# A change to a kernel

A Trainium2 kernel in raw Bass. Each change is traced through the code before it is run; then its result is given, and at the end why.

## The inputs

From the reference program:

~~~python
D_MODEL = 1024
BATCH = 1
SEQ = 512
DEPTH = 1
N_META = 16
EPS = 1e-6
NEG = -1e30
M_HEADS = 8
M_DQK = 64
M_DV = 128
M_CHUNK = 64
A_HEADS = 8
A_NOPE = 128
A_ROPE = 64
A_DV = 128
Q_LORA = 256
KV_LORA = 128
ROPE_THETA = 10000.0
Q_BLOCK = 128
N_EXPERTS = 32
TOP_K = 4
D_FF = 1024
SWIGLU_ALPHA = 1.702
SWIGLU_LIMIT = 7.0
MOE_BLOCK = 128
IN_SIZES = (M_HEADS * M_DQK, M_HEADS * M_DQK, M_HEADS * M_DV, M_HEADS * M_DV,
            2 * M_HEADS, 2 * M_HEADS, Q_LORA, KV_LORA, A_ROPE, 2 * D_MODEL)
D_IN = sum(IN_SIZES)
IN_OFFSETS = tuple(int(s) for s in np.cumsum(IN_SIZES)[:-1])
kernel_name = 'hybrid_mlstm_mla_moe_encoder'
_drawn_inputs = setup_inputs
def setup_inputs(seed: int = 0) -> dict:
    key = jax.random.key(seed)
    ks = jax.random.split(key, 22)
    f32 = jnp.float32
    def nrm(k, shape, scale):
        return jax.random.normal(k, shape, f32) * scale
    def gain(k, shape):
        return 1.0 + 0.02 * jax.random.normal(k, shape, f32)
    f_bias = jnp.linspace(3.0, 6.0, M_HEADS, dtype=f32)[None, None, :]
    return {
        'x': nrm(ks[0], (BATCH, SEQ, D_MODEL), 1.0),
        'meta_tokens': nrm(ks[1], (N_META, D_MODEL), 1.0),
        'norm_mix': gain(ks[2], (DEPTH, D_MODEL)),
        'w_in': nrm(ks[3], (DEPTH, D_MODEL, D_IN), D_MODEL ** -0.5),
        'm_b_i': nrm(ks[4], (DEPTH, 2, M_HEADS), 0.1),
        'm_b_f': f_bias + nrm(ks[5], (DEPTH, 2, M_HEADS), 0.1),
        'm_norm': gain(ks[6], (DEPTH, M_HEADS, M_DV)),
        'w_m_proj': nrm(ks[7], (DEPTH, M_HEADS * M_DV, D_MODEL), (M_HEADS * M_DV) ** -0.5),
        'a_w_uq': nrm(ks[8], (DEPTH, Q_LORA, A_HEADS, A_NOPE + A_ROPE), Q_LORA ** -0.5),
        'a_w_ukv': nrm(ks[9], (DEPTH, KV_LORA, A_HEADS, A_NOPE + A_DV), KV_LORA ** -0.5),
        'a_norm_q': gain(ks[10], (DEPTH, Q_LORA)),
        'a_norm_kv': gain(ks[11], (DEPTH, KV_LORA)),
        'w_a_proj': nrm(ks[12], (DEPTH, A_HEADS * A_DV, D_MODEL), (A_HEADS * A_DV) ** -0.5),
        'w_out': nrm(ks[13], (DEPTH, D_MODEL, D_MODEL), D_MODEL ** -0.5),
        'norm_ffn': gain(ks[14], (DEPTH, D_MODEL)),
        'w_router': nrm(ks[15], (DEPTH, D_MODEL, N_EXPERTS), D_MODEL ** -0.5),
        'b_router': nrm(ks[16], (DEPTH, N_EXPERTS), 0.01),
        'w1': nrm(ks[17], (DEPTH, N_EXPERTS, D_MODEL, 2 * D_FF), D_MODEL ** -0.5),
        'b1': nrm(ks[18], (DEPTH, N_EXPERTS, 2 * D_FF), 0.01),
        'w2': nrm(ks[19], (DEPTH, N_EXPERTS, D_FF, D_MODEL), D_FF ** -0.5),
        'b2': nrm(ks[20], (DEPTH, N_EXPERTS, D_MODEL), 0.01),
        'norm_final': gain(ks[21], (D_MODEL,)),
    }
def setup_inputs(seed=0):
    import zlib
    import numpy as np
    out = dict(_drawn_inputs(seed))
    spreads = {}
    factors = {'m_b_i': 22.425,
     'a_norm_q': 5.521,
     'a_norm_kv': 4.253,
     'b1': 21.918,
     'b2': 25.136,
     'norm_final': 7.527,
     'm_norm': 6.429,
     'norm_ffn': 2.782,
     'b_router': 3.472}
    for name, (base, spread) in spreads.items():
        noise = np.random.default_rng([zlib.crc32(name.encode()), seed]).standard_normal(out[name].shape)
        drawn = base * np.exp(spread * noise) if base else spread * noise
        out[name] = __import__('jax').numpy.asarray(drawn.astype(out[name].dtype))
    for name, factor in factors.items():
        out[name] = (out[name] * factor).astype(out[name].dtype)
    return out
~~~

## The kernel

This version passes the check below. Parts that the changes do not touch are left out, as marked.

~~~python
import numpy as np
from contextlib import ExitStack
import concourse.bass as bass
from concourse import mybir
F32 = mybir.dt.float32
BF16 = mybir.dt.bfloat16
I32 = mybir.dt.int32
ALU = mybir.AluOpType
ACT = mybir.ActivationFunctionType
AX = mybir.AxisListType
P = 128
D = 1024
KT = D // P
T = 512
META = 16
MT = T // P
TK = T + META
# ... lines 18 to 22 left out
E = 32
TOPK = 4
FF = 1024
BANK = 512
SLOT = 2048
SLOTS = 12
NEG = -1e30
EPS = 1e-6
# ... lines 31 to 33 left out
CAP = 96
TT = CAP // 32
QR = D // 4
# ... lines 37 to 42 left out
AT_H, AT_END = MT + 1, 2 * MT + 1
ACT_ML, DVE_ML, DVE_AT, DVE_MX = 24, 41, 30, 1
K_ID, K_ONE, K_MF, K_MB, K_US, K_IO, K_EPS, K_HALF, K_QTR, K_SEL, K_KNO, K_END = 0, 128, 256, 384, 512, 640, 672, 673, 674, 676, 708, 836
# ... lines 46 to 81 left out
class Steps:
    def __init__(self, eng, sem, start=0, per=None):
        self.eng, self.sem, self.start, self.per, self.n = eng, sem, start, per, 0
    def did(self, ins):
        ins.then_inc(self.sem, 1)
        self.n += 1
    def settle(self):
        self.eng.wait_ge(self.sem, self.start + self.n)
    def alone(self, ins):
        self.did(ins)
        self.settle()
    def end(self):
        assert self.per is None or self.per == self.n, (self.per, self.n)
        return self.n
# ... lines 96 to 102 left out
def build(ctx, nc, x, meta, norm_mix, w_in, m_b_i, m_b_f, m_norm, w_m_proj, w_uq, w_ukv, a_norm_q,
# ... lines 104 to 111 left out
    def view(t, at, *dims):
        n = 1
        for d in dims:
            n *= d
        v = t[:, at:at + n]
        if len(dims) == 2:
            v = v.rearrange("p (a b) -> p a b", a=dims[0])
        elif len(dims) == 3:
            v = v.rearrange("p (a b c) -> p a b c", a=dims[0], b=dims[1])
        return v
    ct = sb("ct", K_END)
    ident, ones = ct[:, K_ID:K_ID + P], ct[:, K_ONE:K_ONE + P]
    mask_f, mask_b = ct[:, K_MF:K_MF + P], ct[:, K_MB:K_MB + P]
    before = ct[:, K_US:K_US + P]
    expert_no = ct[:, K_IO:K_IO + E]
    choice_no = ct[:, K_KNO:K_KNO + TOPK * E].rearrange("p (k e) -> p k e", k=TOPK)
    eps_col, half_col = ct[:, K_EPS:K_EPS + 1], ct[:, K_HALF:K_HALF + 1]
    x_sb = sb("x_sb", MT * D)
    xs = view(x_sb, 0, MT, D)
    ring = sb("ring", SLOTS * SLOT)
# ... lines 132 to 157 left out
    ss, rstd = col(8), col(8)
# ... lines 159 to 168 left out
    PS = ctx.enter_context(nc.psum_tensor("PS", [P, 8, BANK], F32))
# ... lines 170 to 172 left out
    x_tile_in = [sem(f"x_tile_in{m}") for m in range(MT + 1)]
    pe_ut, un_ready, rstd_ready, ut_ready = map(sem, ("pe_ut", "un_ready", "rstd_ready", "ut_ready"))
    sumsq_x = sem("sumsq_x")
# ... lines 176 to 198 left out
    wo_in, pe_h, h_out = map(sem, ("wo_in", "pe_h", "h_out"))
# ... lines 200 to 208 left out
    idx_ov = ints[:, 176:179]
    tabs = sb("tabs", 2 * TT * E + 2 * TT + 2 * MT * TOPK + 2 * TT * E)
    tab = view(tabs, 0, TT, E, 2)
    tab_ov = view(tabs, 2 * TT * E, TT, 2)
    AT_TOKEN = 2 * TT * E + 2 * TT + 2 * MT * TOPK
    token_of, plane_of = view(tabs, AT_TOKEN, TT, E), view(tabs, AT_TOKEN + TT * E, TT, E)
# ... lines 215 to 221 left out
    gains_in, wr_in, b1f_in, b1_ready, b1_selected, xt_ready, xt_stored, pe_xt, xtT_ready, pe_lg = map(sem, (
        "gains_in", "wr_in", "b1f_in", "b1_ready", "b1_selected", "xt_ready", "xt_stored", "pe_xt", "xtT_ready", "pe_lg"))
    ex_in, ex_ready, sel_ready, pe_pos, pos_used, xtT0_ready, wrg_ready, rows_ready, table_ready, spare_in, placed, tab_in, idx4_ready = map(sem, (
        "ex_in", "ex_ready", "sel_ready", "pe_pos", "pos_used", "xtT0_ready", "wrg_ready", "rows_ready", "table_ready", "spare_in", "placed", "tab_in", "idx4_ready"))
    g_all_ready, pe_gT, gT_ready, pe_b2, sum_added = map(sem, ("g_all_ready", "pe_gT", "gT_ready", "pe_b2", "sum_added"))
    chunk_in = [sem(f"chunk_in{c}") for c in range(SLOTS)]
    xg_in, y_out = [[sem(f"{name}{n}") for n in range(2)] for name in ("xg_in", "y_out")]
    idx_ready, xgT_ready, w1_used, w2_used, pe_hid, hid_used = map(sem, (
        "idx_ready", "xgT_ready", "w1_used", "w2_used", "pe_hid", "hid_used"))
    g_ready, s_ready, act_ready, actT_ready, pe_y, y_ready = map(sem, (
        "g_ready", "s_ready", "act_ready", "actT_ready", "pe_y", "y_ready"))
    tabo_in, idx_ov_ready = sem("tabo_in"), sem("idx_ov_ready")
# ... lines 234 to 244 stand in the diff
        return n * SLOT
    HALF = TK // 2
    w_misc = view(hm_sb, 0, KT, C_MISC)
    w_if = view(ring, slot(3), KT, P)
    perm = view(ring, slot(3) + KT * P, 2, P)
    un = view(ring, slot(4), 2, D)
    junk = view(ring, slot(5), SLOT)
    meta_sb = view(ring, slot(6), D)
    root = view(ring, slot(7), SLOT)
# ... lines 254 to 263 left out
    DEC = 9 * T
# ... lines 265 to 268 left out
    def diagonal(hh, d):
        at = slot(3) + hh * DEC + d * 5 * T
# ... lines 271 to 283 left out
    prT = [view(ring, slot(5) + n * (MT + 1) * T, MT + 1, T) for n in range(2)]
    r_tmp = view(ring, slot(7) + 2 * T, 2, T)
    rope_q = view(ring, slot(8), 2, T)
    w_f = [[view(ring, slot(9 + p) + n * KT * P, KT, P) for n in range(2)] for p in range(2)]
    sg = view(ring, slot(11), 2, T)
    mix_tmp = view(ring, slot(11) + 2 * T, T)
    w_o = view(ring, slot(4), KT, D)
    xt_dram = dram("xt_dram", [T * 4, QR], F32)
    y_dram = dram("y_dram", [PLANES * T * 4, QR], F32)
    acc_dram = dram("acc_dram", [(T + SPARE) * 4, QR], F32)
    tab_dram = dram("tab_dram", [32 * NQ * E, 2], F32)
# ... lines 295 to 301 stand in the diff
    wuq = w_uq.rearrange("(k p) h n -> p k h n", p=P)
    wukv = w_ukv.rearrange("p h n -> p (h n)")
    wmp = w_m_proj.rearrange("(k p) n -> p k n", p=P)
# ... lines 305 to 307 left out
    gain_f, gain_l = view(at_sb, 0, D), view(at_sb, D, D)
    xt = view(hm_sb, 0, MT, D)
    xtT = [view(uT_sb, n * D, KT, P) for n in range(2)]
    sq_junk = view(uT_sb, KT * T - D, D)
# ... lines 312 to 321 left out
    token_no = view(uT_sb, 0, T)
    mine = [view(uT_sb, T + n * TT * T, TT, T) for n in range(2)]
    end_junk = view(mix_sb, 0, D)
    xg = [view(mix_sb, n * TT * QR, TT, QR) for n in range(2)]
    xgT = [view(mix_sb, (2 + n) * TT * QR, KT, CAP) for n in range(2)]
    act_sb = view(mix_sb, 4 * TT * QR, TT, QR)
    actT = view(hm_sb, 0, KT, CAP)
    y_sb = [view(hm_sb, (1 + n) * TT * QR, TT, QR) for n in range(2)]
    s_sb, g_sb = view(hm_sb, 3 * TT * QR, TT, QR), view(hm_sb, 4 * TT * QR, TT, QR)
    hid_sb = view(low_sb, 0, TT, 2 * QR)
    l_sb = hid_sb[:, :, QR:2 * QR]
    b1_row = view(low_sb, TT * 2 * QR, 2 * QR)
    b1_f = view(low_sb, 0, 2 * FF)
# ... lines 335 to 341 stand in the diff
    def bank(b):
        return PS[:, b, :]
    def group(pe, out, pairs):
# ... lines 345 to 353 left out
    def overflow(eng):
        eng.wait_ge(table_ready, 1)
        return eng.value_load(over_i[0:1, 2 * OVW:2 * OVW + 1], min_val=0, max_val=MAXOVER)
    block = ctx.enter_context(nc.Block())
    @block.sync
    def _(sp):
        def load_x(m):
            dst, src = (xs[:, m, :], x[m * P:(m + 1) * P, :]) if m < MT else (meta_sb[0:META, :], meta)
            sp.dma_start(dst, src).then_inc(x_tile_in[m], 16)
# ... lines 363 to 372 left out
        def load_ml(i, again):
            if again:
                sp.wait_ge(pe_k, i)
            sp.dma_start(wq_s, win[:, :, bass.ds(i * P + C_Q, P)]).then_inc(ml_w[0], 16)
            sp.dma_start(wk_s, win[:, :, bass.ds(i * P + C_K, P)]).then_inc(ml_w[0], 16)
            if again:
                sp.wait_ge(pe_v, i)
            sp.dma_start(wv_s, win[:, :, bass.ds(i * (2 * DV) + C_V, 2 * DV)]).then_inc(ml_w[1], 16)
            if again:
                sp.wait_ge(pe_o, i * 2)
            sp.dma_start(wo_s, win[:, :, bass.ds(i * (2 * DV) + C_O, 2 * DV)]).then_inc(ml_w[2], 16)
# ... lines 384 to 387 left out
        def load_at(i, again):
            if again:
                sp.wait_ge(pe_av2, i)
            for k in range(2):
                for c, w0, w in ((0, 0, NOPE), (2 * NOPE, NOPE, ROPE)):
                    sp.dma_start(w_q[:, k, c:c + 2 * w].rearrange("p (h n) -> p h n", h=2),
                                 wuq[:, k, bass.ds(i * 2, 2), w0:w0 + w]).then_inc(at_w, 16)
            sp.dma_start(w_kv, wukv[:, bass.ds(i * (2 * (NOPE + ADV)), 2 * (NOPE + ADV))]).then_inc(at_w, 16)
        def load_gates(par, n, src, at, j):
            sp.dma_start(w_f[par][n], src[:, :, bass.ds(j * P + at, P)]).then_inc(gx_w[2 * par + n], 16)
# ... lines 398 to 417 left out
        with sp.Fori(1, KT // 2) as i:
            for par in range(2):
                for n in range(2):
                    sp.wait_ge(pe_g, i * 4 + (4 * PAIRS + 2 * par + n - 3))
                    passed(sp)
                    load_gates(par, n, (win, wap)[n], (C_G + D, 0)[n], i * 2 + par)
        sp.wait_ge(mix_ready, 2 * KT + 1)
        sp.dma_start(gain_f, norm_ffn.partition_broadcast(P)).then_inc(gains_in, 16)
        sp.dma_start(gain_l, norm_final.partition_broadcast(P)).then_inc(gains_in, 16)
# ... lines 427 to 434 stand in the diff
                if k < KT - 1:
                    sp.wait_ge(w1_used, i * (KT - 1) + (k + 2 - KT))
                else:
                    sp.wait_ge(pe_hid, i)
                load_w1(k, e)
        def load_down(i, e):
            for c in range(4):
                if c < 3:
                    sp.wait_ge(w2_used, i * 3 + (c - 2))
                else:
                    sp.wait_ge(pe_y, i)
                load_w2(c, e)
        for k in range(KT):
            load_w1(k, 0)
        def store_xt(m):
            sp.wait_ge(xt_ready, m + 1)
            sp.dma_start(xt_rows[m * P:(m + 1) * P, :], xt[:, m, :]).then_inc(xt_stored, 16)
        for m in range(MT - 1):
            store_xt(m)
            if m == 1:
                sp.wait_ge(placed, 16 * 2 * TOPK)
# ... lines 456 to 459 left out
        sp.wait_ge(placed, 16 * MT * TOPK)
        for j in range(2):
            sp.dma_start(tab[32 * j:32 * j + 32].rearrange("p q e v -> p (q e v)"),
                         tab_by[:, 0:TT].rearrange("p q e v -> p (q e v)")).then_inc(tab_in, 16)
        for c in range(4):
            load_w2(c, 0)
        load_up(1, 1)
# ... lines 467 to 478 stand in the diff
            with sp.Fori(0, over) as n:
                sp.wait_ge(y_out[0], n * 48 + (24 * E - 48))
                expert = sp.value_load(over_i[0:1, bass.ds(n, 1)], min_val=0, max_val=E - 1)
                first = sp.value_load(over_i[0:1, bass.ds(n + OVW, 1)], min_val=0, max_val=NQ - TT)
                for j in range(4):
                    sp.dma_start(tab_ov[32 * j:32 * j + 32], tab_by[:, bass.ds(first, TT), bass.ds(expert, 1), :].rearrange("p q e v -> p q (e v)")).then_inc(tabo_in, 16)
                load_up(n + E, expert)
                load_down(n + E, expert)
# ... lines 487 to 500 stand in the diff
        st = Steps(pool, pool_steps)
        with nc.allow_non_contiguous_dma(reason="small vectors turned to columns"):
            pool.dma_start(g_q, a_norm_q.rearrange("(k p) -> p k", p=P)).then_inc(small_in, 16)
# ... lines 504 to 511 left out
        for n, m in enumerate(ORDER):
            r = P if m < MT else META
            pool.wait_ge(sumsq_x, n + 1)
            st.alone(nc.gpsimd.tensor_scalar(rstd[0:r, m:m + 1], ss[0:r, m:m + 1], 1.0 / D, EPS, ALU.mult, ALU.add))
            nc.gpsimd.tensor_tensor(rstd[0:r, m:m + 1], rstd[0:r, m:m + 1], half_col[0:r, :], ALU.pow).then_inc(rstd_ready, 1)
        by = "p k (n c) -> p k n c"
# ... lines 518 to 525 left out
        def clear_plane(k):
            pool.dma_start(y_by[:, bass.ds(k, 1), :, :].rearrange("p k m n -> p (k m) n"),
                           zeros.unsqueeze(1).broadcast_to([P, MT, D])).then_inc(spare_zeroed, 16)
# ... lines 529 to 535 left out
        def norms(i):
            st = Steps(pool, pool_steps, i * 2 + base, 2)
            for hh in range(2):
                for d in range(2):
                    src = m_dram[bass.ds(i * 2 + (32 * d + hh), 1), :]
                    pool.dma_start(m_bc[:, hh, d, :], src.partition_broadcast(P)).then_inc(ml_m, 16)
            clear_plane(i)
            for hh in range(2):
# ... lines 544 to 546 left out
                nc.gpsimd.tensor_tensor(hrs[:, hh, :], hrs[:, hh, :], half_bc, ALU.pow).then_inc(hrs_ready, 1)
# ... lines 548 to 553 left out
        st = Steps(pool, pool_steps, base_p)
        pool.dma_start(pair.rearrange("p m k v -> p (m k v)"), c_pair).then_inc(wr_in, 16)
        pool.dma_start(w_r, w_router.rearrange("(k p) n -> p k n", p=P)).then_inc(wr_in, 16)
        pool.dma_start(b_r, b_router.partition_broadcast(P)).then_inc(wr_in, 16)
# ... lines 558 to 560 left out
        nc.gpsimd.tensor_tensor(w_r, w_r, g_ffn.unsqueeze(2).broadcast_to([P, KT, E]), ALU.mult).then_inc(wrg_ready, 1)
# ... lines 562 to 574 left out
        def root_h(m):
            pool.wait_ge(sumsq_x, AT_H + m + 1)
            st.alone(nc.gpsimd.tensor_scalar(rstd[:, m:m + 1], ss[:, m:m + 1], 1.0 / D, EPS, ALU.mult, ALU.add))
            nc.gpsimd.tensor_tensor(rstd[:, m:m + 1], rstd[:, m:m + 1], half_col, ALU.pow).then_inc(rstd_ready, 1)
# ... lines 579 to 592 left out
        for m in range(MT):
# ... lines 594 to 597 left out
            if m == MT - 1:
# ... lines 599 to 602 left out
                pool.wait_ge(xt_stored, 16 * MT)
# ... lines 604 to 607 left out
        def put_rows(n, idx):
            for t in range(TT):
                pool.indirect_dma_start(out=y_dram, out_offset=bass.IndirectOffsetOnAxis(ap=idx[:, t:t + 1], axis=0),
                                        in_=y_sb[n][:, t, :], in_offset=None,
                                        bounds_check=4 * PLANES * T - 1, oob_is_err=False).then_inc(y_out[n], 16)
        def add_rows(idx):
            for t in range(TT):
                pool.indirect_dma_start(out=acc_dram, out_offset=bass.IndirectOffsetOnAxis(ap=idx[:, t:t + 1], axis=0),
                                        in_=y_over[:, t, :], in_offset=None, compute_op=ALU.add).then_inc(y_out[0], 16)
        def gather_expert(n, e, at):
            pool.wait_ge(xgT_ready, e - 1)
            passed(pool)
            nc.gpsimd.tensor_copy(idx_g[n].unsqueeze(2), idx4[:, :, bass.ds(e, 1)]).then_inc(idx_ready, 1)
            pool.wait_ge(idx_ready, at)
            passed(pool)
            gather(n, [idx_g[n][:, t:t + 1] for t in range(TT)])
        def put_expert(n, e, at, again=True):
            pool.wait_ge(y_ready, e + 2)
            if again:
                pool.wait_ge(y_out[n], (e - n) * 24)
            passed(pool)
            nc.gpsimd.tensor_copy(idx_s[n].unsqueeze(2), put4[:, :, bass.ds(e, 1)]).then_inc(idx_ready, 1)
            pool.wait_ge(idx_ready, at)
            passed(pool)
            put_rows(n, idx_s[n])
        for e in range(1, 4):
            if e >= 2:
                pool.wait_ge(xgT_ready, e - 1)
# ... lines 636 to 639 left out
        with pool.Fori(1, E // 2 - 2) as i:
            for n in range(2):
                put_expert(n, i * 2 + n, i * 4 + (1 + 2 * n))
# ... lines 643 to 648 stand in the diff
                pool.wait_ge(idx_ov_ready, n + 1)
                pool.wait_ge(y_out[0], n * 48 + (24 * E - 48))
                pool.wait_ge(xt_stored, 32 * MT)
                pool.wait_ge(y_out[1], 24 * E - 48)
                passed(pool)
                gather(0, [idx_ov[:, t:t + 1] for t in range(TT)])
# ... lines 655 to 664 stand in the diff
        with nc.allow_non_contiguous_dma(reason="a small vector turned to columns"):
            act.dma_start(g_mix, norm_mix.rearrange("(k p) -> p k", p=P)).then_inc(gain_in, 16)
        for n, m in enumerate(ORDER):
            r = P if m < MT else META
            src = xs[:, m, :] if m < MT else meta_sb[0:META, :]
            act.wait_ge(x_tile_in[m], 16)
            act.wait_ge(sumsq_x, n)
            nc.scalar.activation(junk[0:r, 0:D], src, ACT.Square, accum_out=ss[0:r, m:m + 1]).then_inc(sumsq_x, 1)
        act.wait_ge(sumsq_x, MT + 1)
        act.wait_ge(pe_misc, CKV_DONE)
        nc.scalar.activation(in_two(junk[:, 0:TK]), halves(4), ACT.Square).then_inc(sq_ready, 1)
# ... lines 676 to 685 left out
        for n in range(2):
            nc.scalar.activation(junk[:, TK + n * T:TK + (n + 1) * T], bank(6 + n), ACT.Square).then_inc(sq_ready, 1)
# ... lines 688 to 690 left out
        nc.scalar.copy(in_two(krT[0:ROPE, :]), PS[0:ROPE, 1:3, 0:HALF]).then_inc(kr_copied, 1)
        nc.scalar.copy(krT[ROPE:P, META:META + HALF], PS[ROPE:P, 1, 0:HALF]).then_inc(kr_copied, 1)
        nc.scalar.copy(krT[ROPE:P, META + HALF:TK], PS[ROPE:P, 2, 0:HALF - META]).then_inc(kr_copied, 1)
        nc.scalar.copy(krT[ROPE:P, 0:META], PS[ROPE:P, 2, HALF - META:HALF]).then_inc(kr_copied, 1)
# ... lines 695 to 725 left out
        with act.Fori(0, PAIRS) as i:
            act.wait_ge(pe_aq, i * 2 + 1)
            for hh in range(2):
                nc.scalar.copy(qn[:, hh, :], bank(hh)).then_inc(aq_ready, 1)
            act.wait_ge(pe_ak, i + 1)
            for hh in range(2):
                nc.scalar.copy(kn[:, hh, hh * META:hh * META + T], bank(4 + hh)).then_inc(ak_ready, 1)
# ... lines 733 to 736 left out
            def turned_p(m):
                for hh in range(2):
                    act.wait_ge(pe_pt, i * 8 + (2 * m + hh + 1))
                    nc.scalar.copy(prT[hh][:, 0:MT, m * P:(m + 1) * P], bank(4 + hh).rearrange("p (a b) -> p a b", a=MT)).then_inc(ptx_ready, 1)
            gate_exp(0)
            for m in range(MT):
                for hh in range(2):
# ... lines 744 to 747 left out
                    nc.scalar.activation(pr[:, n % 4, :].rearrange("p (a b) -> p a b", a=2), PS[:, 2 * hh:2 * hh + 2, 0:HALF], ACT.Exp, bias=neg_max[:, n:n + 1],
                                         scale=(NOPE + ROPE) ** -0.5, accum_out=row_sum[:, n:n + 1]).then_inc(exp_ready, 1)
# ... lines 750 to 759 left out
        st = Steps(act, act_steps, base)
        def square(m):
            act.wait_ge(h_out, 2 * (m + 1))
            act.wait_ge(sumsq_x, AT_H + m)
            nc.scalar.activation(sq_junk, xs[:, m, :], ACT.Square, accum_out=ss[:, m:m + 1]).then_inc(sumsq_x, 1)
        def turned_h(m):
# ... lines 766 to 768 left out
            nc.scalar.copy(xtT[m % 2][:, 4:8, :], bank(5).rearrange("p (a b) -> p a b", a=4)).then_inc(xtT_ready, 1)
# ... lines 770 to 772 left out
        def turned_gates(m):
            act.wait_ge(pe_gT, m + 1)
            nc.scalar.copy(gT[E * m:E * m + E, :], PS[E * m:E * m + E, 7, 0:P]).then_inc(gT_ready, 1)
# ... lines 776 to 790 left out
        def copied_b1(e):
            act.wait_ge(pe_b1, e + 1)
            act.wait_ge(hid_used, e)
            nc.scalar.copy(b1_row, bank(B1_BANK)).then_inc(b1_copied, 1)
        def sigmoid(e):
            copied_b1(e)
            act.wait_ge(g_ready, e + 1)
            nc.scalar.activation(s_sb, g_sb, ACT.Sigmoid, scale=1.702).then_inc(s_ready, 1)
        def y_rows(e, n, stored, dst=None):
# ... lines 800 to 806 stand in the diff
        for e in range(2):
            select(e, ct[:, K_SEL + e:K_SEL + e + 1])
        act.wait_ge(placed, 16 * MT * TOPK)
        for j in range(2, 4):
            act.dma_start(tab[32 * j:32 * j + 32].rearrange("p q e v -> p (q e v)"),
# ... lines 812 to 818 left out
        with act.Fori(1, E // 2 - 2) as i:
            for n in range(2):
                sigmoid(i * 2 + (1 + n))
                select(1 - n, ct[:, bass.ds(i * 2 + (K_SEL + 3 + n), 1)])
                y_rows(i * 2 + n, n, i * 48)
# ... lines 824 to 834 stand in the diff
                act.wait_ge(pe_hid, n + E)
# ... lines 836 to 845 stand in the diff
        def scale(i, hh):
            dve.wait_ge(hrs_ready, i * 2 + (hh + 1))
            r = hrs[:, hh, :].unsqueeze(2).broadcast_to([P, MT, DV])
            nc.vector.tensor_tensor(h_sb[:, hh], h_sb[:, hh], r, ALU.mult).then_inc(h_ready, 1)
        def gated(i, hh):
            dve.wait_ge(pe_t, i * 2 + (hh + 1))
            nc.vector.scalar_tensor_tensor(hmT[:, bass.ds(i * 2 + hh, 1), :], bank(5 + hh).unsqueeze(1), g_pair[:, hh:hh + 1],
# ... lines 853 to 860 left out
        for n, m in enumerate(ORDER):
            r = P if m < MT else META
            src = xs[:, m, :] if m < MT else meta_sb[0:META, :]
            dve.wait_ge(rstd_ready, n + 1)
            dve.wait_ge(x_tile_in[m], 16)
            if n >= 2:
                dve.wait_ge(pe_ut, 2 * (n - 1))
            nc.vector.tensor_scalar(un[0:r, n % 2, :], src, rstd[0:r, m:m + 1], None, ALU.mult).then_inc(un_ready, 1)
# ... lines 869 to 937 left out
        def ml_pair(i, before):
# ... lines 939 to 943 left out
            for hh in range(2):
                for d, msk in enumerate((mask_f, mask_b)):
                    for j in range(MT):
                        dst = (dec_f, dec_b)[d](hh, j)[:, j * P:(j + 1) * P]
# ... lines 948 to 952 left out
            nc.vector.tensor_copy(kT[:, T:T + P].rearrange("p (a b) -> p a b", a=8),
                                  PS[:, 2, T - KA:TK - KA].unsqueeze(1).broadcast_to([P, 8, META])).then_inc(k_ready, 1)
# ... lines 955 to 1008 left out
        with dve.Fori(0, PAIRS) as i:
# ... lines 1010 to 1031 left out
            def gate_mix(par):
                dve.wait_ge(pe_g, i * 4 + (2 * par + 2))
                st.settle()
                nc.vector.tensor_tensor(mixT[:, bass.ds(i * 2 + par, 1), :], bank(7).unsqueeze(1), sg[:, par:par + 1, :], ALU.mult).then_inc(mix_ready, 1)
# ... lines 1036 to 1054 left out
            for hh in range(2):
                dve.wait_ge(pe_ao, i * 2 + (hh + 1))
                nc.vector.tensor_copy(attT[:, bass.ds(i * 2 + hh, 1), :], bank(4 + hh).unsqueeze(1)).then_inc(ao_ready, 1)
# ... lines 1058 to 1060 left out
        with dve.Fori(0, KT // 2) as i:
            st = Steps(dve, dve_steps, i * (2 * DVE_MX) + base, 2 * DVE_MX)
            for par in range(2):
# ... lines 1064 to 1069 left out
                nc.vector.tensor_tensor(mix, mix, mix_tmp.unsqueeze(1), ALU.add).then_inc(mix_ready, 1)
            st.end()
        base += DVE_MX * KT
        st = Steps(dve, dve_steps, base)
        V = nc.vector
        def add_h(m, c):
            dve.wait_ge(pe_h, 2 * m + c + 1)
            xo = xs[:, m, c * BANK:(c + 1) * BANK]
            V.tensor_tensor(xo, xo, bank(2 * (m % 2) + c), ALU.add).then_inc(h_out, 1)
# ... lines 1079 to 1081 left out
        def normed(m):
            dve.wait_ge(rstd_ready, AT_H + m + 1)
            dve.wait_ge(gains_in, 32)
            V.scalar_tensor_tensor(xt[:, m, :], xs[:, m, :], rstd[:, m:m + 1], gain_f, ALU.mult, ALU.mult).then_inc(xt_ready, 1)
        def choose(m):
            dve.wait_ge(rstd_ready, AT_H + m + 1)
# ... lines 1088 to 1138 left out
        def add_b2(m, c):
            dve.wait_ge(pe_b2, MT * c + m + 1)
            xo = xs[:, m, c * BANK:(c + 1) * BANK]
            V.tensor_tensor(xo, xo, bank(B2_BANK[c][m]), ALU.add).then_inc(sum_added, 1)
# ... lines 1143 to 1167 left out
        last = MT - 1
# ... lines 1169 to 1177 left out
        def turned_x(n, gathers):
            dve.wait_ge(xg_in[n], gathers)
            V.transpose(xgT[n].rearrange("p k (t c) -> p t k c", t=TT), xg[n].rearrange("p t (c k) -> p t k c", k=KT)).then_inc(xgT_ready, 1)
# ... lines 1181 to 1186 left out
        def tokens(of, plane, v, st=st):
            st.alone(V.tensor_scalar(plane, v, 1.0 / T, -(T - 1) / 2 / T, ALU.mult, ALU.add))
            st.alone(V.tensor_scalar(plane, plane, ROUND, -ROUND, ALU.add, ALU.add))
            st.alone(V.tensor_scalar(plane, plane, PLANES - 1.0, -float(T), ALU.min, ALU.mult))
            st.alone(V.tensor_tensor(of, v, plane, ALU.add))
        quarter = ct[:, K_QTR:K_QTR + 1]
# ... lines 1193 to 1195 left out
        V.tensor_scalar(idx4, token_of, 4.0, quarter, ALU.mult, ALU.add).then_inc(idx4_ready, 1)
# ... lines 1197 to 1200 left out
        st.alone(V.tensor_tensor(ov_cmp, cum_over.unsqueeze(1).broadcast_to([P, OVW, E]),
                                 expert_no[:, 0:OVW].unsqueeze(2).broadcast_to([P, OVW, E]), ALU.is_le))
        st.did(V.tensor_tensor(ov_tmp, ov_cmp, n_over.unsqueeze(1).broadcast_to([P, OVW, E]), ALU.mult))
        st.did(V.tensor_reduce(ov_e, ov_cmp, AX.X, ALU.add))
        st.settle()
        st.alone(V.tensor_reduce(ov_b, ov_tmp, AX.X, ALU.add))
        st.alone(V.tensor_tensor(ov_b, expert_no[:, 0:OVW], ov_b, ALU.subtract))
        st.alone(V.tensor_scalar(ov_b, ov_b, float(TT), float(TT), ALU.mult, ALU.add))
        st.did(V.tensor_scalar(over_i[:, 0:OVW], ov_e, E - 1.0, None, ALU.min))
# ... lines 1210 to 1220 stand in the diff
            dve.wait_ge(g_ready, e + 1)
            st.alone(V.scalar_tensor_tensor(l_sb, l_sb, 1.0, g_sb, ALU.add, ALU.mult))
            dve.wait_ge(s_ready, e + 1)
            for t in range(TT):
                V.scalar_tensor_tensor(act_sb[:, t, :], l_sb[:, t, :], gates(t), s_sb[:, t, :], ALU.mult, ALU.mult).then_inc(act_ready, 1)
            if following is not None:
                turned_x(*following)
            dve.wait_ge(act_ready, e * TT + TT)
            dve.wait_ge(pe_y, e)
# ... lines 1230 to 1255 stand in the diff
            adds[0] += 1
        def add_planes(ms):
            for m in ms:
                dve.wait_ge(x_tile_in[m], 32)
            for k in range(TOPK):
                for m in ms:
                    if k < BY_DVE[m]:
                        if k:
                            dve.wait_ge(sum_added, adds[0] + 1 - len(ms))
                        add_plane(m, k)
        def add_last(m):
            dve.wait_ge(pe_last, m + 1)
            dve.wait_ge(sum_added, adds[0])
# ... lines 1269 to 1289 stand in the diff
        def turn_u(n):
            r = P if ORDER[n] < MT else META
            pe.wait_ge(un_ready, n + 1)
            for g in range(2):
                if n >= 2:
                    pe.wait_ge(ut_ready, 2 * (n - 2) + g + 1)
                for k in range(4):
                    last = nc.tensor.transpose(bank(2 * (n % 2) + g)[:, k * r:(k + 1) * r], un[0:r, n % 2, (4 * g + k) * P:(4 * g + k + 1) * P], ident[0:r, 0:r])
# ... lines 1298 to 1335 left out
        def turn_gates():
# ... lines 1337 to 1341 left out
            nc.tensor.transpose(PS[:, 3, MT * 40:(MT + 1) * 40], a_rep[0:40, :], ident[0:40, 0:40]).then_inc(pe_misc, 1)
# ... lines 1343 to 1438 left out
        def att_pair(i, filled=0):
# ... lines 1440 to 1457 left out
            def turn_p(m):
# ... lines 1459 to 1462 left out
                for hh in range(2):
                    for j in range(MT):
                        at = hh * (TK + META) + j * P
# ... lines 1466 to 1512 left out
        def project(m, c, half):
            if half == 0 and m >= 2:
                pe.wait_ge(h_out, 2 * (m - 2) + c + 1)
# ... lines 1516 to 1519 left out
        def turn_h(m):
            pe.wait_ge(h_out, 2 * m + 2)
# ... lines 1522 to 1531 left out
        def positions(m):
# ... lines 1533 to 1537 left out
            nc.tensor.matmul(PS[:, POS[m], E:2 * E], before, sel[:, m, :], start=m == 0, stop=True).then_inc(pe_pos, 1)
        def turn_gates(m):
# ... lines 1540 to 1542 left out
            nc.tensor.matmul(PS[E * m:E * m + E, 7, 0:P], ex[:, m, :], ident, start=True, stop=True).then_inc(pe_gT, 1)
        def bias2(c):
            for m in range(MT):
                nc.tensor.matmul(bank(B2_BANK[c][m]), gT[E * m:E * m + E, :], b2_sb[E * m:E * m + E, c * BANK:(c + 1) * BANK], start=True, stop=True).then_inc(pe_b2, 1)
# ... lines 1547 to 1561 left out
        last = MT - 1
# ... lines 1563 to 1569 left out
                for j in range(4):
                    row = nc.tensor.matmul(PS[32 * j:32 * j + 32, 5, 2 * t:2 * t + 2], mine0[:, n, 32 * t:32 * t + 32], token1[:, n, :], start=n == 0, stop=n == 1)
        row.then_inc(pe_pos, 1)
# ... lines 1573 to 1595 stand in the diff
                if k % 2 == 0:
# ... lines 1597 to 1634 stand in the diff
                up_start(n + E, 0)
# ... lines 1636 to 1660 stand in the diff
    import concourse.bacc as bacc
    from concourse.bass_utils import run_bass_kernel_spmd
    nc = bacc.Bacc("TRN2", target_bir_lowering=False, num_devices=1)
# ... lines 1664 to 1669 left out
    out = nc.dram_tensor("out_dram", (T, D), F32, kind="ExternalOutput").ap()
# ... lines 1671 to 1673 left out
~~~

## The check

Each version is built for the chip and then run in the instruction-level simulator with its race detector on. The run must end, and the outputs must be finite and agree with the reference within bounds. A version can fail by a data race, a semaphore race, a deadlock, NaN or inf, wrong values, a read of memory that it has not written, or a refusal by the build. The simulator fills memory that was never written with NaN and refuses most reads of bytes that still belong to an earlier tile.

## Change 1, to the kernel above

~~~diff
--- before.py
+++ after.py
@@ -234,11 +234,11 @@
     pe_b1, b1_copied = sem("pe_b1"), sem("b1_copied")
     expert_steps = sem("expert_steps")
     tab0_in, mine0_ready = sem("tab0_in"), sem("mine0_ready")
-    BY_DVE = [TOPK, TOPK, TOPK - 1, TOPK - 1]
+    BY_DVE = [TOPK, TOPK, TOPK - 1, TOPK]
     ROWS0_DONE, TOTALS_DONE = MT + 1, MT + 2
     POS = [6, 6, 6, 0]
-    B2_BANK = [[0, 1, 2, 7], [3, 4, 5, 6]]
-    B1_BANK = 7
+    B2_BANK = [[4, 5, 6, 7], [0, 1, 2, 3]]
+    B1_BANK, Y_BANK = 7, 4
     token_in, mine_ready, pe_last, last_added = map(sem, ("token_in", "mine_ready", "pe_last", "last_added"))
     out_ready, out_stored = sem("out_ready"), sem("out_stored")
     def slot(n):
@@ -295,7 +295,8 @@
     xt_rows = xt_dram.rearrange("(t c) n -> t (c n)", c=4)
     acc_rows = acc_dram.rearrange("(t c) n -> t (c n)", c=4)
     y_by = y_dram.rearrange("(k m p c) n -> p k m (c n)", k=PLANES, m=MT, p=P)
-    planes = [view(ring, slot(n), TOPK, D) for n in (0, 2, 8, 10)]
+    planes = [view(ring, slot(n), TOPK, D) for n in (8, 10, 4, 6)]
+    w2_last = [view(ring, slot(n), 2, D) for n in range(4)]
     y_over = view(at_sb, 0, TT, QR)
     tab_by = tab_dram.rearrange("(p q e) v -> p q e v", p=32, q=NQ)
     win = w_in.rearrange("(k p) n -> p k n", p=P)
@@ -335,7 +336,7 @@
     b1_by = b1_part.rearrange("p (c n) -> p c n", c=2)
     CHUNK_SLOT = [0, 1, 2, 3, 8, 9, 10, 11, 4, 5, 6, 7]
     w1_c = [view(ring, slot(CHUNK_SLOT[c]), 2, FF) for c in range(8)]
-    done = [view(ring, slot(4 + m), D) for m in range(MT)]
+    done = [planes[m][:, 0, :] for m in range(MT)]
     w2_c = [view(ring, slot(CHUNK_SLOT[8 + c]), 2, D) for c in range(4)]
     w1v = w1.rearrange("e (p k) n -> p e k n", p=P)
     w2v = w2.rearrange("e (p k) n -> p e k n", p=P)
@@ -427,8 +428,8 @@
         def load_w1(k, e):
             sp.dma_start(w1_c[k].rearrange("p c n -> p (c n)"),
                          w1v[:, bass.ds(e, 1), k, :].rearrange("p e n -> p (e n)")).then_inc(chunk_in[k], 16)
-        def load_w2(c, e):
-            sp.dma_start(w2_c[c].rearrange("p k n -> p (k n)"),
+        def load_w2(c, e, dst=w2_c):
+            sp.dma_start(dst[c].rearrange("p k n -> p (k n)"),
                          w2v[:, bass.ds(e, 1), 2 * c:2 * c + 2, :].rearrange("p e k n -> p (e k n)")).then_inc(chunk_in[8 + c], 16)
         def load_up(i, e):
             for k in range(KT):
@@ -467,12 +468,29 @@
         with sp.Fori(2, E) as i:
             load_up(i, i)
             load_down(i - 1, i - 1)
-        sp.wait_ge(table_ready, 1)
-        sp.dma_start(token_no, c_token.partition_broadcast(P)).then_inc(token_in, 16)
-        load_down(E - 1, E - 1)
+        for c in range(4):
+            sp.wait_ge(w1_used, (E - 1) * (KT - 1) + c + 1)
+            load_w2(c, E - 1, w2_last)
+        for n in range(2):
+            sp.wait_ge(y_out[n], 24 * E - 48)
         over = overflow(sp)
+        for m in range(MT):
+            if m == 0:
+                sp.wait_ge(w1_used, (E - 1) * (KT - 1) + 6)
+            elif m == 1:
+                sp.wait_ge(pe_hid, E)
+            elif m == 2:
+                sp.wait_ge(w2_used, (E - 2) * 3 + 2)
+            else:
+                sp.wait_ge(pe_y, E - 1)
+            sp.dma_start(planes[m], y_by[:, :, m, :]).then_inc(x_tile_in[m], 16)
+        def store_out(m, n):
+            sp.wait_ge(out_ready, n * MT + m + 1)
+            sp.dma_start(out[m * P:(m + 1) * P, :], done[m]).then_inc(out_stored, 16)
+        for m in range(MT):
+            store_out(m, 0)
         with sp.If(over > 0):
-            sp.wait_ge(sum_added, 2 * MT)
+            sp.wait_ge(out_stored, 16 * MT)
             for m in range(MT):
                 sp.dma_start(acc_rows[m * P:(m + 1) * P, :], xs[:, m, :]).then_inc(xt_stored, 16)
             sp.wait_ge(xt_stored, 32 * MT)
@@ -487,14 +505,9 @@
             sp.wait_ge(y_out[0], over * 48 + (24 * E - 48))
             for m in range(MT):
                 sp.dma_start(xs[:, m, :], acc_rows[m * P:(m + 1) * P, :]).then_inc(xt_stored, 16)
-        for n in range(2):
-            sp.wait_ge(y_out[n], 24 * E - 48)
-        sp.wait_ge(pe_hid, E)
-        for m in range(MT):
-            sp.dma_start(planes[m], y_by[:, :, m, :]).then_inc(x_tile_in[m], 16)
-        for m in range(MT):
-            sp.wait_ge(out_ready, m + 1)
-            sp.dma_start(out[m * P:(m + 1) * P, :], done[m]).then_inc(out_stored, 16)
+            for m in range(MT):
+                store_out(m, 1)
+            sp.wait_ge(out_stored, 32 * MT)
         sp.wait_ge(out_stored, 16 * MT)
     @block.gpsimd
     def _(pool):
@@ -643,6 +656,12 @@
                 gather_expert(n, i * 2 + (4 + n), i * 4 + (2 + 2 * n))
         for e in range(E - 4, E - 2):
             put_expert(e % 2, e, e + E - 3)
+        def root_end(m, n):
+            pool.wait_ge(sumsq_x, AT_END + n * MT + m + 1)
+            st.alone(nc.gpsimd.tensor_scalar(rstd[:, m:m + 1], ss[:, m:m + 1], 1.0 / D, EPS, ALU.mult, ALU.add))
+            nc.gpsimd.tensor_tensor(rstd[:, m:m + 1], rstd[:, m:m + 1], half_col, ALU.pow).then_inc(rstd_ready, 1)
+        for m in range(MT):
+            root_end(m, 0)
         over = overflow(pool)
         with pool.If(over > 0):
             with pool.Fori(0, over) as n:
@@ -655,10 +674,8 @@
                 pool.wait_ge(y_ready, n + (E + 2))
                 passed(pool)
                 add_rows(idx_ov)
-        for m in range(MT):
-            pool.wait_ge(sumsq_x, AT_END + m + 1)
-            st.alone(nc.gpsimd.tensor_scalar(rstd[:, m:m + 1], ss[:, m:m + 1], 1.0 / D, EPS, ALU.mult, ALU.add))
-            nc.gpsimd.tensor_tensor(rstd[:, m:m + 1], rstd[:, m:m + 1], half_col, ALU.pow).then_inc(rstd_ready, 1)
+            for m in range(MT):
+                root_end(m, 1)
     @block.scalar
     def _(act):
         st = Steps(act, act_steps)
@@ -800,7 +817,7 @@
             act.wait_ge(pe_y, e + 1)
             if stored is not None:
                 act.wait_ge(y_out[n], stored)
-            nc.scalar.copy(y_sb[n] if dst is None else dst, PS[:, 3:3 + TT, 0:QR]).then_inc(y_ready, 1)
+            nc.scalar.copy(y_sb[n] if dst is None else dst, PS[:, Y_BANK:Y_BANK + TT, 0:QR]).then_inc(y_ready, 1)
         def select(n, column):
             nc.scalar.copy(b1_sel[n][:, :], column.broadcast_to([P, 32])).then_inc(b1_selected, 1)
         act.sem_inc(y_ready, 1)
@@ -824,11 +841,19 @@
         sigmoid(E - 3)
         select(1, ct[:, K_SEL + E - 1:K_SEL + E])
         y_rows(E - 4, 0, 24 * E - 96)
+        act.wait_ge(table_ready, 1)
+        act.dma_start(token_no, c_token.partition_broadcast(P)).then_inc(token_in, 16)
         sigmoid(E - 2)
         y_rows(E - 3, 1, 24 * E - 96)
         sigmoid(E - 1)
         y_rows(E - 2, 0, 24 * E - 48)
         y_rows(E - 1, 1, 24 * E - 48)
+        def square_end(m, n):
+            act.wait_ge(sumsq_x, AT_END + n * MT + m)
+            nc.scalar.activation(end_junk, xs[:, m, :], ACT.Square, accum_out=ss[:, m:m + 1]).then_inc(sumsq_x, 1)
+        for m in range(MT):
+            act.wait_ge(last_added, m + 1)
+            square_end(m, 0)
         over = overflow(act)
         with act.If(over > 0):
             with act.Fori(0, over) as n:
@@ -836,10 +861,10 @@
                 select(0, ct[:, bass.ds(act.value_load(over_i[0:1, bass.ds(n, 1)], min_val=0, max_val=E - 1) + K_SEL, 1)])
                 sigmoid(n + E)
                 y_rows(n + E, 0, n * 48 + (24 * E - 48), y_over)
-        for m in range(MT):
-            act.wait_ge(last_added, m + 1)
-            act.wait_ge(sumsq_x, AT_END + m)
-            nc.scalar.activation(end_junk, xs[:, m, :], ACT.Square, accum_out=ss[:, m:m + 1]).then_inc(sumsq_x, 1)
+            act.wait_ge(xt_stored, 48 * MT)
+            act.wait_ge(rstd_ready, AT_END + MT)
+            for m in range(MT):
+                square_end(m, 1)
     @block.vector
     def _(dve):
         st = Steps(dve, dve_steps)
@@ -1210,11 +1235,11 @@
         st.did(V.tensor_scalar(over_i[:, OVW:2 * OVW], ov_b, float(NQ - TT), 0.0, ALU.min, ALU.max))
         st.settle()
         V.tensor_copy(over_i[:, 2 * OVW:2 * OVW + 1], cum_over[:, E - 1:E]).then_inc(table_ready, 1)
-        def activate(e, gates, following=None, before=None):
+        def activate(e, gates, following=None, before=None, at=0):
             st = Steps(dve, expert_steps, e * 2 if before is None else before, 2)
             dve.wait_ge(pe_hid, e + 1)
             dve.wait_ge(b1_copied, e + 1)
-            V.tensor_tensor(hid_sb, PS[:, 0:TT, :], b1_row.unsqueeze(1).broadcast_to([P, TT, 2 * QR]), ALU.add).then_inc(hid_used, 1)
+            V.tensor_tensor(hid_sb, PS[:, at:at + TT, :], b1_row.unsqueeze(1).broadcast_to([P, TT, 2 * QR]), ALU.add).then_inc(hid_used, 1)
             dve.wait_ge(hid_used, e + 1)
             V.tensor_scalar(g_sb, hid_sb[:, :, 0:QR], 7.0, None, ALU.min).then_inc(g_ready, 1)
             st.alone(V.tensor_scalar(l_sb, l_sb, -7.0, 7.0, ALU.max, ALU.min))
@@ -1230,26 +1255,16 @@
             V.transpose(actT.rearrange("p k (t c) -> p t k c", t=TT), act_sb.rearrange("p t (c k) -> p t k c", k=KT)).then_inc(actT_ready, 1)
         turned_x(1, 48)
         for e in range(2):
-            activate(e, lambda t: tab[:, t, e, 1:2], (e, 96))
+            activate(e, lambda t: tab[:, t, e, 1:2], (e, 96), at=Y_BANK * (1 - e))
         with dve.Fori(1, E // 2 - 1) as i:
             for n in range(2):
                 activate(i * 2 + n, lambda t: tab[:, t, bass.ds(i * 2 + n, 1), 1], (n, i * 48 + 96))
-        for e in range(E - 2, E):
-            activate(e, lambda t: tab[:, t, e, 1:2])
+        activate(E - 2, lambda t: tab[:, t, E - 2, 1:2])
         dve.wait_ge(token_in, 16)
         for n in range(2):
             for t in range(TT):
                 V.tensor_scalar(mine[n][:, t, :], token_no, token_of[:, t, E - 2 + n:E - 1 + n], None, ALU.is_equal).then_inc(mine_ready, 1)
-        over = overflow(dve)
-        with dve.If(over > 0):
-            with dve.Fori(0, over) as n:
-                dve.wait_ge(tabo_in, n * 64 + 64)
-                st = Steps(dve, expert_steps, n * 6 + 2 * E, 6)
-                tokens(token_of[:, :, 0], plane_of[:, :, 0], tab_ov[:, :, 0], st)
-                V.tensor_scalar(idx_ov, token_of[:, :, 0], 4.0, quarter, ALU.mult, ALU.add).then_inc(idx_ov_ready, 1)
-                turned_x(0, n * 48 + (24 * E + 48))
-                activate(n + E, lambda t: tab_ov[:, t, 1:2], None, n * 6 + (2 * E + 4))
-            dve.wait_ge(xt_stored, 48 * MT)
+        activate(E - 1, lambda t: tab[:, t, E - 1, 1:2])
         adds = [2 * MT]
         def add_plane(m, k):
             V.tensor_tensor(xs[:, m, :], xs[:, m, :], planes[m][:, k, :], ALU.add).then_inc(sum_added, 1)
@@ -1269,21 +1284,32 @@
             xo = xs[:, m, :].rearrange("p (j n) -> p j n", j=4)
             rows = PS[:, 4 * (m % 2):4 * (m % 2) + 4, 0:QR]
             V.tensor_tensor(xo, xo, rows, ALU.add).then_inc(last_added, 1)
-        def finish(m):
-            dve.wait_ge(rstd_ready, AT_END + m + 1)
+        def finish(m, n):
+            dve.wait_ge(rstd_ready, AT_END + n * MT + m + 1)
             V.scalar_tensor_tensor(done[m], xs[:, m, :], rstd[:, m:m + 1], gain_l, ALU.mult, ALU.mult).then_inc(out_ready, 1)
-        add_planes([0])
-        add_planes([1])
+        for m in range(MT - 1):
+            add_planes([m])
         add_last(0)
-        add_planes([2])
+        add_planes([MT - 1])
         add_last(1)
-        finish(0)
-        add_planes([3])
+        finish(0, 0)
         add_last(2)
-        finish(1)
+        finish(1, 0)
         add_last(3)
-        finish(2)
-        finish(3)
+        finish(2, 0)
+        finish(3, 0)
+        over = overflow(dve)
+        with dve.If(over > 0):
+            with dve.Fori(0, over) as n:
+                dve.wait_ge(tabo_in, n * 64 + 64)
+                st = Steps(dve, expert_steps, n * 6 + 2 * E, 6)
+                tokens(token_of[:, :, 0], plane_of[:, :, 0], tab_ov[:, :, 0], st)
+                V.tensor_scalar(idx_ov, token_of[:, :, 0], 4.0, quarter, ALU.mult, ALU.add).then_inc(idx_ov_ready, 1)
+                turned_x(0, n * 48 + (24 * E + 48))
+                activate(n + E, lambda t: tab_ov[:, t, 1:2], None, n * 6 + (2 * E + 4))
+            dve.wait_ge(xt_stored, 48 * MT)
+            for m in range(MT):
+                finish(m, 1)
     @block.tensor
     def _(pe):
         pe.wait_ge(const_in, 16)
@@ -1573,23 +1599,24 @@
         pe.wait_ge(pos_used, MT)
         group(pe, PS[:, 6, 2 * E:3 * E], [(ones, sel[:, n, :]) for n in range(MT)]).then_inc(pe_pos, 1)
         turn_gates(last)
-        def up_start(e, n):
+        def up_start(e, n, same_banks=True):
             pe.wait_ge(b1_selected, e + 1)
-            pe.wait_ge(hid_used, e)
+            if same_banks:
+                pe.wait_ge(hid_used, e)
             pe.wait_ge(b1_copied, e)
             passed(pe)
             for j in range(4):
                 last = nc.tensor.matmul(PS[32 * j:32 * j + 32, B1_BANK, :].rearrange("p (c n) -> p c n", c=2), b1_sel[n][:, :],
                                  b1_by[:, :, j * QR:(j + 1) * QR], start=True, stop=True)
             last.then_inc(pe_b1, 1)
-        def up(e, n, k):
+        def up(e, n, k, at=0):
             pe.wait_ge(chunk_in[k], e * 16 + 16)
             for t in range(TT):
                 for j in range(4):
-                    last = nc.tensor.matmul(PS[32 * j:32 * j + 32, t, :].rearrange("p (c n) -> p c n", c=2), xgT[n][:, k, 32 * t:32 * t + 32],
+                    last = nc.tensor.matmul(PS[32 * j:32 * j + 32, at + t, :].rearrange("p (c n) -> p c n", c=2), xgT[n][:, k, 32 * t:32 * t + 32],
                                             w1_c[k][:, :, j * QR:(j + 1) * QR], start=k == 0, stop=k == KT - 1)
             last.then_inc(pe_hid if k == KT - 1 else w1_used, 1)
-        def down(e):
+        def down(e, w2_in=w2_c):
             pe.wait_ge(actT_ready, e + 1)
             pe.wait_ge(y_ready, e + 1)
             for k in range(KT):
@@ -1597,38 +1624,66 @@
                     pe.wait_ge(chunk_in[8 + k // 2], e * 16 + 16)
                 for t in range(TT):
                     for j in range(4):
-                        last = nc.tensor.matmul(PS[32 * j:32 * j + 32, 3 + t, 0:QR], actT[:, k, 32 * t:32 * t + 32],
-                                                w2_c[k // 2][:, k % 2, j * QR:(j + 1) * QR], start=k == 0, stop=k == KT - 1)
+                        last = nc.tensor.matmul(PS[32 * j:32 * j + 32, Y_BANK + t, 0:QR], actT[:, k, 32 * t:32 * t + 32],
+                                                w2_in[k // 2][:, k % 2, j * QR:(j + 1) * QR], start=k == 0, stop=k == KT - 1)
                 if k % 2 == 1:
                     last.then_inc(pe_y if k == KT - 1 else w2_used, 1)
-        def step(e, n):
+        def step(e, n, same_banks=True):
             pe.wait_ge(xgT_ready, e + 1)
-            up_start(e, n)
+            up_start(e, n, same_banks)
             for k in range(KT):
                 up(e, n, k)
             down(e - 1)
-        pe.wait_ge(h_out, 2 * MT)
         pe.wait_ge(gT_ready, MT)
-        bias2(0)
         pe.wait_ge(xtT_ready, MT)
         pe.wait_ge(xtT0_ready, MT)
         pe.wait_ge(idx4_ready, 1)
         pe.wait_ge(pos_used, MT + 1)
+        bias2(0)
+        pe.wait_ge(h_out, 2 * MT)
         bias2(1)
         pe.wait_ge(b1_ready, 3)
         pe.wait_ge(sum_added, MT)
-        up_start(0, 0)
+        up_start(0, 0, False)
         pe.wait_ge(xgT_ready, 1)
         for k in range(KT):
-            up(0, 0, k)
+            up(0, 0, k, Y_BANK)
         pe.wait_ge(sum_added, 2 * MT)
-        with nc.Fori(0, E // 2 - 1, engines=[pe.engine], head_slot={pe.engine: 0}) as i:
+        step(1, 1, False)
+        step(2, 0)
+        with nc.Fori(1, E // 2 - 1, engines=[pe.engine], head_slot={pe.engine: 0}) as i:
             step(i * 2 + 1, 1)
             step(i * 2 + 2, 0)
         step(E - 1, 1)
-        down(E - 1)
+        def rows_of(m, n):
+            for t in range(TT):
+                for j in range(4):
+                    r = slice(32 * j, 32 * j + 32)
+                    last = nc.tensor.matmul(PS[:, 4 * (m % 2) + j, 0:QR], mine[n][r, t, m * P:(m + 1) * P], y_sb[n][r, t, :],
+                                            start=n + t == 0, stop=BY_DVE[m] == TOPK and n + t == TT)
+            return last
+        pe.wait_ge(mine_ready, 2 * TT)
+        pe.wait_ge(hid_used, E)
+        pe.wait_ge(y_ready, E)
+        rows_of(0, 0)
+        down(E - 1, w2_last)
+        pe.wait_ge(y_ready, E + 1)
+        pe.wait_ge(b1_copied, E)
+        for m in range(MT):
+            if m >= 2:
+                pe.wait_ge(last_added, m - 1)
+            if m:
+                rows_of(m, 0)
+            last = rows_of(m, 1)
+            if BY_DVE[m] < TOPK:
+                pe.wait_ge(x_tile_in[m], 32)
+                for j in range(4):
+                    last = nc.tensor.matmul(PS[:, 4 * (m % 2) + j, 0:QR], ident, planes[m][:, TOPK - 1, j * QR:(j + 1) * QR],
+                                            start=False, stop=True)
+            last.then_inc(pe_last, 1)
         over = overflow(pe)
         with pe.If(over > 0):
+            pe.wait_ge(last_added, MT)
             with pe.Fori(0, over) as n:
                 pe.wait_ge(y_ready, n + (E + 1))
                 pe.wait_ge(xgT_ready, n + (E + 1))
@@ -1636,25 +1691,6 @@
                 for k in range(KT):
                     up(n + E, 0, k)
                 down(n + E)
-            pe.wait_ge(y_ready, over + (E + 1))
-            pe.wait_ge(hid_used, over + E)
-        pe.wait_ge(mine_ready, 2 * TT)
-        pe.wait_ge(y_ready, E + 1)
-        for m in range(MT):
-            if m >= 2:
-                pe.wait_ge(last_added, m - 1)
-            for n in range(2):
-                for t in range(TT):
-                    for j in range(4):
-                        r = slice(32 * j, 32 * j + 32)
-                        last = nc.tensor.matmul(PS[:, 4 * (m % 2) + j, 0:QR], mine[n][r, t, m * P:(m + 1) * P], y_sb[n][r, t, :],
-                                                start=n + t == 0, stop=BY_DVE[m] == TOPK and n + t == TT)
-            if BY_DVE[m] < TOPK:
-                pe.wait_ge(x_tile_in[m], 32)
-                for j in range(4):
-                    last = nc.tensor.matmul(PS[:, 4 * (m % 2) + j, 0:QR], ident, planes[m][:, TOPK - 1, j * QR:(j + 1) * QR],
-                                            start=False, stop=True)
-            last.then_inc(pe_last, 1)
 _CORE = ["norm_mix", "w_in", "m_b_i", "m_b_f", "m_norm", "w_m_proj", "a_w_uq", "a_w_ukv", "a_norm_q",
          "a_norm_kv", "w_a_proj", "w_out", "norm_ffn", "w_router", "b_router", "w1", "b1", "w2", "b2"]
 def kernel(**inputs):
~~~

### Trace

1. Inventory, in diff order.
 - `BY_DVE[3]` becomes 4. `B2_BANK` is now banks 4-7 then 0-3. `Y_BANK = 4` is new.
 - `planes` move to slots 8, 10, 4, 6. `w2_last` takes slots 0-3. `done[m]` is plane 0 of each.
 - SP: `load_w2` takes `dst`. The last down weights have new waits. Plane loads and first stores precede the overflow block, which stores again.
 - Pool, ACT: `root_end` and `square_end` run before overflow and again inside it. ACT loads `token_no`.
 - DVE: `activate` gets `at`. `mine` moves before expert 31, the final sums before overflow.
 - PE: the bias2 order, expert 0 in banks 4-6, `rows_of(0, 0)` before the last down, overflow last.

2. Early PSUM. Can `bias2(0)` in banks 4-7 meet an unread bank? It follows `gT_ready` MT (bank 7), `xtT_ready` (bank 5), `xtT0_ready`, `idx4_ready`, and `pos_used` MT+1 (bank 6). `bias2(1)` in banks 0-3 follows `h_out` 8. `up(0, 0, k, Y_BANK)` follows `sum_added` 4; the order of the `add_b2` calls is left out. `up(1)` in banks 0-2 follows `sum_added` 8. These waits cover the printed uses.

3. Experts 0 to 2. Expert 0 is read with `at=4`, expert 1 with `at=0`, as PE writes them. `step(1, 1, False)` omits `hid_used` 1, but bank 7 still needs `b1_copied` 1, and banks 0-2 are not expert 0's. `down(0)` writes banks 4-6 after `actT_ready` 1, itself after `hid_used` 1. `step(2, 0)` restores the `hid_used` 2 wait before banks 0-2 are reused. Middle trip i=7 runs experts 15 and 16 with those waits. Banks 0-2, 4-6 and 7 stay disjoint.

4. Slot reuse at the tail. `w2_last[c]` overwrites `w1_c[c]` after `w1_used` 217+c+1, which is `up(31)` at k=c. `planes[0]` (slots 8, 9) waits for 223, k=5. `planes[1]` (slots 10, 11) waits for `pe_hid` 32. `planes[2]` (slots 4, 5) waits for `w2_used` 92, which is `down(30)` k=3. `planes[3]` waits for `pe_y` 31. Every old reader has finished.

5. Semaphores of those loads. Can load 31 on `chunk_in[8 + c]` be in flight beside load 30? The last SP loop trip is i=31: `load_up(31, 31)`, then `load_down(30, 30)`. For c=0 the latter waits for `w2_used` 88, meaning `down(29)` k=1, and issues the load that carries the semaphore from 480 to 496. The last c=3 load waits for `pe_y` 30.

6. SP then runs `sp.wait_ge(w1_used, (E - 1) * (KT - 1) + c + 1)`, 218 for c=0, and issues `load_w2(0, 31, w2_last)` on the same `chunk_in[8]`. Does 218 prove load 30 landed? It is posted inside `step(31, 1)`, whose order is `up_start`, `up(31, k)` for all k, then `down(30)`. The consumer of load 30, `pe.wait_ge(chunk_in[8 + k // 2], e * 16 + 16)` with e=30, wants 496 and stands after all of `up(31)`. `up(31)` k=0 waits for `chunk_in[0]`, fed by a load issued before `load_down(30)`. Its `hid_used` 31 wait concerns expert 30's hidden rows, not its down weights. No link leads through load 30's completion.

7. So 16 increments of load 30 and 16 of load 31 can be outstanding from 480. With 10 engines finished for load 30 and 6 for load 31, the count is 496 and `down(30)` reads `w2_c[0]` with parts missing. The Trainium skill, "DMA: Bandwidth & Descriptors", states that two DMAs in flight sharing a semaphore can fill each other's count, and that one queue gives no completion order. Sharing the SP queue therefore does not close this. The same holds for c=1 to 3 at 219, 220 and 221.

8. Did the removed code have a guard? `load_down(E - 1, E - 1)` waited for `w2_used` 91, 92, 93 and `pe_y` 31. Each is posted by `down(30)` after its matching `chunk_in` wait, so load 30 had been counted in full. The new waits on `w1_used` protect the destination slot but drop that order. The middle trips keep it: at i=15 load 14's c=0 waits for `w2_used` 40, `down(13)` k=1, after load 13 was consumed.

9. The final sum. `rows_of(0, 0)` writes banks 0-3 after `hid_used` 32 and reads `y_sb[0]` after `y_ready` 32; with the initial 1, that is `y_rows(30)`. `down(31)` starts only banks 4-6, so the partial sum keeps its bits. m=1 needs banks 4-7, covered by `y_ready` 33 and `b1_copied` 32. m=2 and m=3 wait for `last_added` 1 and 2. Only m=2 takes plane 3 through the identity. The sum over `planes` matches `BY_DVE`.

10. Could `mine` or `token_no` deadlock? ACT issues the load after `y_rows(28)`, DVE needs it after `activate(30)`, PE after `step(31)`. ACT's earlier waits need none of these. `mine` ends at 512+2*3*512 = 3584, within `uT_sb`, which reaches at least 4096. No cycle.

11. Is `done` safe? `finish(0, 0)` overwrites plane 0 after `add_last(0)` waited for `sum_added`. For m=2, PE reads plane 3, not plane 0. `end_junk` covers `mix_sb` 0-1023, over `xg`; Pool gathers overflow rows only after four `root_end` calls, each behind the squares. Clean.

12. Overflow. SP waits for `out_stored` 64 before copying `xs`, and all loads into slots 0-11 follow. PE waits for `last_added` 4. ACT squares again after `xt_stored` 192 and `rstd_ready` 13. DVE's second `finish` also waits for 192, and the second stores wait for `out_ready` 5 to 8. Counts agree.

13. Forecast. Banks, final counts and the slots' old readers are ordered. The fault met first is at `down(30)`: its wait for 496 on `chunk_in[8]` can be met by increments of load 30 and of load 31, with no ordering between them. The missing order exists on every schedule; early data use depends on timing. A semaphore race is expected. The remaining doubt is whether the detector treats one queue's completions as ordered.

Verdict before the run: it fails with a semaphore race (chance of passing: 30 in 100).

### Result

The version failed with a semaphore race.

~~~text
SemaphoreRace: PE (I-5256) waits for semaphore $222 chunk_in8 >= 496, which can be met by SP (I-371) (incremented it to 496) and also by SP (I-395) (incremented it to 512): on hardware the wait may pass after either.
~~~

## Trying a fix

Steps 6 and 7 found this. The message's PE wait for 496 on chunk_in8 is that of down(30); I-371 is load 30, which brings 496, and I-395 is the w2_last load, which brings 512. SP must first see load 30 counted in full, for all four c.

~~~diff
--- before.py
+++ after.py
@@ -470,4 +470,5 @@
             load_down(i - 1, i - 1)
         for c in range(4):
+            sp.wait_ge(chunk_in[8 + c], (E - 1) * 16)
             sp.wait_ge(w1_used, (E - 1) * (KT - 1) + c + 1)
             load_w2(c, E - 1, w2_last)
~~~

Only load 30 can lift each semaphore from 480 to 496, so SP issues load 31 after the increments that down(30) counts; its own increments then cannot race that wait. SP waits only for DMAs it has already issued, so no cycle arises. Slots, final counts, overflow counts and the number of semaphores stay as they were. The remaining risk is a fault in the reordered tail that the early stop hid, perhaps one resting on left-out lines. Chance of passing: 82 in 100.

The patched version passed the check.

The pass confirms that a wait for load 30's full count before load 31 closes the race, and the check found no second fault behind it; the patched version was not run on a chip. The patch cures the fault. `w2_last`, its early loads and the `w1_used` waits stay. Given up is the overlap of load 30's landing with load 31 on each semaphore; the loop covers all four.

## Why change 1 failed

The Trainium skill, "DMA: Bandwidth & Descriptors", decides the case: two DMAs in flight on one semaphore can fill each other's count. An increment that a wait did not count is safe if it is ordered after the wait, or after the increments counted; load 31 had neither order. Before the change, `w2_used` and `pe_y` gave the first.

A chip can be harmed: `down(30)` could read part of expert 29's weights. That harm was not run.

The trace in hindsight. The forecast was right, and by the true cause. Steps 6 and 7 decided it, and step 8 correctly found the lost waits, 91 to 93 and `pe_y` 31.

The result settles the doubt of step 13: for a wait on a semaphore that two loads in flight both increment, the checker does not treat one SP queue's completions as ordered. Step 2 rested partly on the left-out order of the `add_b2` calls. The trace named no second fault, and the patched version, which keeps the banks and slots it cleared, showed none.

To carry over. When a prefetch moves to a new buffer but keeps its completion semaphore, check that what it waits for before issue proves that the previous load on that semaphore has been counted in full, by its consumer or by any other wait that is ordered before the issue, besides proving that the destination is free.
